# A change to a kernel

A Trainium2 kernel in Tile. Each change is traced through the code before it is run; then its result is given, and at the end why.

## The inputs

From the reference program:

~~~python
D_MODEL = 1024
BATCH = 1
SEQ = 256
DEPTH = 1
HEAD_DIM = 64
N_BRANCH = 4
BRANCH_WIDTH = D_MODEL // 2
SWA_HEADS = BRANCH_WIDTH // HEAD_DIM
SWA_KV_HEADS = SWA_HEADS // 4
SWA_WINDOW = 128
SWA_BLOCK = 128
CONV_CH = BRANCH_WIDTH
CONV_WIDTH = 31
FOX_HEADS = BRANCH_WIDTH // HEAD_DIM
FOX_QBLOCK = 128
FOX_FGATE_BIAS = 3.0
MOBA_HEADS = BRANCH_WIDTH // HEAD_DIM
MOBA_BLOCK = 256
MOBA_TOPK = 3
MOBA_QCHUNK = 128
D_FF = 2816
FFN_CONV_WIDTH = 3
REL_BUCKETS = 32
REL_MAX_DIST = 128
N_BIAS_HEADS = SWA_HEADS + MOBA_HEADS
EPS = 1e-6
NEG = -1e30
IN_SIZES = (
    SWA_HEADS * HEAD_DIM, SWA_KV_HEADS * HEAD_DIM, SWA_KV_HEADS * HEAD_DIM,
    2 * CONV_CH,
    FOX_HEADS * HEAD_DIM, FOX_HEADS * HEAD_DIM, FOX_HEADS * HEAD_DIM, FOX_HEADS,
    MOBA_HEADS * HEAD_DIM, MOBA_HEADS * HEAD_DIM, MOBA_HEADS * HEAD_DIM,
    N_BRANCH * D_MODEL,
)
D_IN = sum(IN_SIZES)
IN_SPLITS = tuple(int(s) for s in np.cumsum(IN_SIZES)[:-1])
CHUNK = 64
Q_BLOCK = 128
X_HEADS = 4
def setup_inputs(seed=0):
    out = dict(first_inputs(seed))
    for name, value in second_inputs(seed + 1).items():
        if name != "x":
            out[name + "_2"] = value
    return out
def setup_inputs(seed=0):
    import zlib
    import numpy as np
    out = dict(_drawn_inputs(seed))
    spreads = {}
    factors = {'sinks': 3.907,
     'lambda_k2_2': 3.256,
     'xattn_norm_g_2': 5.12,
     'mem_norm_g_2': 5.295,
     'b_gu_2': 47.185,
     'b_down_2': 54.216,
     'final_norm_g_2': 7.928,
     'ffn_norm_g_2': 6.332,
     'b_router_2': 8.0}
    for name, (base, spread) in spreads.items():
        noise = np.random.default_rng([zlib.crc32(name.encode()), seed]).standard_normal(out[name].shape)
        drawn = base * np.exp(spread * noise) if base else spread * noise
        out[name] = __import__('jax').numpy.asarray(drawn.astype(out[name].dtype))
    for name, factor in factors.items():
        out[name] = (out[name] * factor).astype(out[name].dtype)
    return out
~~~

## The kernel

This version passes the check below. Parts that the changes do not touch are left out, as marked.

~~~python
import math
from contextlib import ExitStack, contextmanager
import numpy as np
import concourse.bass as bass
import concourse.tile as tile
from concourse import mybir
from concourse._compat import with_exitstack
from concourse.masks import make_identity
F32 = mybir.dt.float32
F32R = mybir.dt.float32r
BF16 = mybir.dt.bfloat16
I32 = mybir.dt.int32
# ... lines 13 to 16 left out
PSUM = bass.MemoryType.PSUM
NEG = -1e30
P = 128
T = 256
D = 1024
DFF = 2816
NFC = DFF // P
NE = 32
TOPK = 4
CAP = 64
# ... lines 27 to 35 left out
def kernel_body(ctx: ExitStack, tc: tile.TileContext, A, out, probe=None, stop=None):
    nc = tc.nc
    V, S, G, PE = nc.vector, nc.scalar, nc.gpsimd, nc.tensor
    ld = nc.sync.dma_start
# ... lines 40 to 42 left out
    def pr(name, ap):
        if probe and name in probe:
            ld(probe[name], ap)
# ... lines 46 to 54 left out
    const = ctx.enter_context(tc.tile_pool(name="const", reuse_waits="tile", bufs=1))
# ... lines 56 to 63 left out
    small = b0.enter_context(tc.tile_pool(name="small0", reuse_waits="tile", bufs=2))
# ... lines 65 to 71 left out
    def ps(name, tag="mm"):
        return pst["pool"].tile([P, 512], F32, tag=tag, name=name, bufs=pst["tags"][tag])
    psum_phase("b1", mm=3, sc=2, tr=2, y=1)
    ident = const.tile([P, P], F32, name="ident")
    make_identity(nc, ident)
# ... lines 77 to 82 left out
    wr = pn.tile([P, 8, NE], F32, name="wr")
# ... lines 84 to 87 left out
    def warm(n, tag):
        pw = ps(f"warm{rawc[0]}", tag)
        rawc[0] += 1
        for _ in range(n):
            PE.matmul(pw[:, :P], nhalf[:, 0:1].to_broadcast([P, P]), nhalf[:, 0:1].to_broadcast([P, P]),
# ... lines 93 to 95 left out
    x_t = const.tile([P, 2, D], F32, name="x_t")
    for b in range(2):
        ld(x_t[:, b, :], A["x"][0, b * P:(b + 1) * P, :])
    def rows(dst, r0, ap, n):
        with nc.allow_non_contiguous_dma(reason="vectors of 4 KB"):
            ld(dst[r0:r0 + n, :], ap)
    vec = {}
# ... lines 103 to 109 left out
    def finish_vecs(v, pool=None):
        name, items, rt = v
        n = sum(k for _, _, k in items)
        pt = ps(f"{name}_ps", "tr")
        PE.transpose(pt[:, :n], rt[:n, :], ident[:n, :n])
# ... lines 115 to 117 left out
        for nm, ap, k in items:
            r0 = r - 4 if nm == "ffn" and nm in vec else r
            vec[nm] = ct[:, r0:r + k]
# ... lines 121 to 128 left out
    ld(sinkb[:, 0, :], A["sinks"].broadcast_to([P, 8]))
    bfb = small.tile([P, 8], F32, name="bfb", bufs=1)
    ld(bfb, A["b_fgate"].broadcast_to([P, 8]))
    rbt = small.tile([16, 32], F32, name="rbt", bufs=1)
    with nc.allow_non_contiguous_dma(reason="512 numbers"):
        ld(rbt, A["rel_bias"].rearrange("b h -> h b"))
    def raw_tile(shape, pieces):
        rawc[0] += 1
        t = rawp.tile(shape, F32, tag="raw", name=f"raw{rawc[0]}")
        for dst, src in pieces(t):
            last["R"] = ld(dst, src)
# ... lines 140 to 168 left out
    def f_units(w, col0, n, nk=8):
        for c in range(0, n, 2):
            m = min(2, n - c)
            t = raw_tile([P, nk, m * P], lambda t: [(t, kview(w, slice(col0 + c * P, col0 + (c + m) * P)))])
# ... lines 173 to 182 left out
    def dense_steps(act, w, col0, n, nk, evac, tag="mm"):
        po = [ps(f"dt{rawc[0]}_{b}", tag) for b in range(2)]
# ... lines 185 to 194 left out
    def dense_t(*args, **kw):
        for _ in dense_steps(*args, **kw):
# ... lines 197 to 204 left out
        return small.tile([P, 2, 2], F32, tag="ss", name=f"{name}_ss", bufs=2)
# ... lines 206 to 210 left out
    def half(h):
        return slice(h * 512, (h + 1) * 512)
# ... lines 213 to 217 left out
        return small.tile([P, 2], F32, tag="rs2", name=f"{name}_r", bufs=2)
    def scaled(xs, src, r):
        for h in range(2):
            for b in range(2):
                V.tensor_scalar(xs[:, b, half(h)], src[:, b, half(h)], r[:, b:b + 1], None, op0=ALU.mult)
    def f_pair(pool, name, tags=("ahi", "alo"), bufs=1):
        return tuple(pool.tile([P, 8, T], F32R, tag=t, name=f"{name}_{q}", bufs=bufs) for t, q in zip(tags, "hl"))
    def every(n, c):
        f = n * P * (c // n) + c % n
        return slice(f, f + n * P - n + 1, n)
    def turn(src, c2, name, pstag, diag=None, n=1):
        pt = ps(f"{name}_t{c2}", pstag)
        for i in range(2):
            for b in range(2):
                o, x = pt[:, i * T + b * P:i * T + (b + 1) * P], src[:, b, every(n, 2 * c2 + i)]
                if diag is None:
                    PE.transpose(o, x, ident)
# ... lines 235 to 237 left out
    def to_f(dst, src, g, name, part=(0, 1, 2, 3), pstag="tr", diag=None):
# ... lines 239 to 249 left out
    for b in range(2):
        for h in range(2):
            sq(ss, xs[:, b, half(h)], x_t[:, b, half(h)], h, b, V if h else S)
    r = rstd2(ss, 1e-6, small_r("h1"))
    dg = xs[:, :, :P]
    for b in range(2):
        V.tensor_scalar(dg[:, b, :], ident, r[:, b:b + 1], None, op0=ALU.mult)
    hact = f_pair(pn, "h1")
    h1_last = {"V": to_f(hact, x_t, vec["ln1"], "h1", diag=dg)}
# ... lines 259 to 261 left out
    def rel_bias():
        frev = p1.tile([16, NJ], F32, tag="xln", name="frev")
        starts = bucket_starts()
        for b in range(32):
            j0, j1 = T - starts[b + 1], T - starts[b]
            G.tensor_copy(frev[:, j0:j1], rbt[:, b:b + 1].to_broadcast([16, j1 - j0]))
# ... lines 268 to 270 left out
    def scr_steps():
        with behind({"R": last["R"]}):
            ld(scr1, frev)
        yield
        with behind({"R": last["R"]}):
            ld(scr, scr1.unsqueeze(1).to_broadcast([16, P, NJ]))
        yield
    def toeplitz(name, h0):
        t = pn.tile([P, 8, T], F32, tag="t8", name=name, bufs=2)
        with behind({"R": last["R"]}):
            ld(t, bass.AP(tensor=scr.tensor, offset=h0 * P * NJ + P - 1,
# ... lines 282 to 286 left out
    def taps(c, on_v):
        def first():
            (V if on_v else G).tensor_scalar(convo[:, c, :], hconv[:, c, 0:T], vec["conv_w"][:, c:c + 1],
                                             vec["conv_b"][:, c:c + 1], op0=ALU.mult, op1=ALU.add)
        yield first
        for k in range(1, 31):
            def tap(k=k):
                w = vec["conv_w"][:, k * 4 + c:k * 4 + c + 1]
# ... lines 295 to 313 left out
    def ub_chunks():
        nonlocal frev, scr_step
        for c in range(0, 4, 1):
            t = raw_tile([P, 8, 2, P], lambda t: [
                (t[:, :, 0, :], kview(w_in, slice(768 + c * P, 768 + (c + 1) * P))),
                (t[:, :, 1, :], kview(w_in, slice(1280 + c * P, 1280 + (c + 1) * P)))])
# ... lines 320 to 332 left out
            if c == 1:
                finish_vecs(v1, small)
                V.tensor_scalar(vec["conv_w"], vec["conv_w"], 0.5, None, op0=ALU.mult)
# ... lines 336 to 346 left out
    for g0, g1 in ((0, 388), (388, 774), (774, 1160)):
        n = g1 - g0
        po = [ps(f"tg{g0}_{b}") for b in range(2)]
# ... lines 350 to 383 left out
    def swa_qk():
        t = pn.tile([P, 5, T], F32, tag="k8", name="swaqk", bufs=2)
        tr = [raw_tile([P, 8, 2, P], lambda t_: [
            (t_[:, :, 0, :], kview(w_in, slice(h * P, (h + 1) * P))),
            (t_[:, :, 1, :], kview(w_in, slice((h + 2) * P, (h + 3) * P)))]) for h in range(2)]
        for c in range(4):
            h, o = divmod(c, 2)
            u = split(tr[h][:, :, :, o * 64:(o + 1) * 64], [P, 8, 2, 64])
# ... lines 392 to 402 left out
    def attention(name, qk, kchunk, vcol, bias, sink=None, extra=None, cq=None):
        yh = p1.tile([P, 4, T], F32R, tag="yh", name=f"{name}_yh", bufs=3)
        yl = p1.tile([P, 4, T], F32R, tag="yl", name=f"{name}_yl", bufs=3)
        for p in range(4):
# ... lines 407 to 441 left out
            for j in range(2):
                ptr = ps(f"{name}t{p}{j}", "tr")
                for b in (1, 0):
# ... lines 445 to 447 left out
                    for s in range(b + 1):
                        o = (b if s == 0 else 2) * P
                        PE.transpose(ptr[:, o:o + P], pm[:, s * P:(s + 1) * P], ident)
# ... lines 451 to 472 left out
    v5 = load_vecs("v5", [("attn", r128(A["attn_norm_g_2"]), 8), ("xattn", r128(A["xattn_norm_g_2"]), 8),
                     ("memn", r128(A["mem_norm_g_2"]), 8), *(("ffn", A["ffn_norm_g_2"].rearrange("o (k p j) -> (o k) p j", p=P, j=2)[:, :, j], 4) for j in range(2)),
# ... lines 475 to 485 left out
    V.tensor_scalar(ab, ab, 1.0, None, op0=ALU.add)
    S.activation(lg, ab, AF.Ln)
    V.tensor_scalar(y0, y0, 0.0, None, op0=ALU.min)
    V.tensor_sub(nlf, lg, y0)
    cps = ps("cps", "tr")
# ... lines 491 to 500 left out
    for q in range(3):
        rows_ = slice(32 * q, 32 * q + 8)
        G.tensor_copy(pick[rows_, :], ident[rows_, rows_])
        for b in range(2):
            G.tensor_copy(nlr[:, b, rows_], nlf[:, b * 8:(b + 1) * 8])
    crp = ps("crp", "tr")
# ... lines 507 to 516 left out
    def fox_extra(sc, p, j, b):
        h = 2 * p + j
        n = (b + 1) * P
        PE.matmul(sc[:, :n], pick[:72, h:h + 1].to_broadcast([72, P]), crow[:72, :n], start=False, stop=True)
# ... lines 521 to 528 left out
    def gate_proj(n, y, first):
        gu = f_units(w_in, 4872 + n * D, 8)
        wb = A["w_br"][0, n]
        for d2 in range(4):
            cols = slice(d2 * T, (d2 + 1) * T)
            for i in range(2):
                d = 2 * d2 + i
                u = next(gu)
                pg = ps(f"g{n}_{d}")
                mm3_f(pg[:, :T], u, hact, 8)
                tg = small.tile([P, T], F32, tag="th", name=f"tg{n}_{d}")
                S.activation(tg, pg[:, :T], AF.Tanh, scale=0.5, bias=vec["b_gate"][:, n * 8 + d:n * 8 + d + 1])
# ... lines 541 to 550 left out
                pp = ps(f"p{n}_{d}")
# ... lines 552 to 561 left out
    for nm in ("fw0", "fw1", "fw2", "fb"):
        V.tensor_scalar(vec[nm][:, :NFC], vec[nm][:, :NFC], 0.5, None, op0=ALU.mult)
    V.tensor_scalar(vec["subln"], vec["subln"], 1.0 - LAM_INIT, None, op0=ALU.mult)
    V.tensor_mul(vec["fgattn"], vec["fgattn"], vec["attn"])
    V.tensor_scalar(vec["b_gate"], vec["b_gate"], 0.5, None, op0=ALU.mult)
    V.tensor_scalar(vec["cln_g"], vec["cln_g"], 0.5, None, op0=ALU.mult)
    V.tensor_scalar(vec["cln_b"], vec["cln_b"], 0.5, None, op0=ALU.mult)
# ... lines 569 to 571 left out
    for b in range(2):
        pt = ps(f"cl{b}", "tr")
        for c in range(4):
            PE.transpose(pt[:, c * P:(c + 1) * P], convo[:, c, b * P:(b + 1) * P], ident)
        bs = small.tile([P, 6], F32, tag="bs", name=f"bs{b}")
        mv = small.tile([P, 2], F32, tag="mv", name=f"mv{b}")
        V.bn_stats(out=bs, in_=pt)
        V.bn_aggr(out=mv, in_=bs)
# ... lines 580 to 583 left out
    for c in range(4):
        pt = ps(f"clt{c}", "tr")
        for b in range(2):
            PE.transpose(pt[:, b * P:(b + 1) * P], xln[:, b, c * P:(c + 1) * P], ident)
        hb = small.tile([P, T], F32, tag="hb", name=f"hb{c}")
        S.activation(hb, pt[:, :T], AF.Identity, scale=vec["cln_g"][:, c:c + 1], bias=vec["cln_b"][:, c:c + 1])
        th = small.tile([P, T], F32, tag="th", name=f"clth{c}")
        S.activation(th, hb, AF.Tanh)
        V.scalar_tensor_tensor(hb, th, 1.0, hb, op0=ALU.add, op1=ALU.mult)
# ... lines 593 to 596 left out
    for b in range(2):
        ld(mem_t[:, b, :], A["mem_2"][0, b * P:(b + 1) * P, :])
    mj = p1.tile([P, D], F32, tag="convo", name="mj")
    ss = sums("hm")
    for b in range(2):
        for h in range(2):
            sq(ss, mj[:, half(h)], mem_t[:, b, half(h)], h, b, V if h else S)
    scaled(mem_t, mem_t, rstd2(ss, 1e-5, small_r("hm")))
    hm = f_pair(pn, "hm", ("t8", "t8"), 2)
    to_f(hm, mem_t, vec["memn"], "hm")
# ... lines 607 to 621 left out
    def go(g, n=99):
        for _ in range(n):
# ... lines 624 to 632 left out
    def add_x(h, ss, junk=None):
        def f(b, po):
            V.tensor_add(x_t[:, b, half(h)], po, x_t[:, b, half(h)])
            sq(ss, ps(f"jk{rawc[0]}", "y") if junk is None else junk[:, b, half(h)], x_t[:, b, half(h)], h, b)
# ... lines 637 to 641 left out
    scaled(xs, x_t, rstd2(ss, 1e-6, small_r("h2")))
    pr("xm", x_t)
# ... lines 644 to 647 left out
    psum_phase("b2", mm=3, da=4, tr=1)
    b2 = ctx.enter_context(ExitStack())
    p2 = b2.enter_context(tc.tile_pool(name="b2", reuse_waits="tile", bufs=1))
    small = b2.enter_context(tc.tile_pool(name="small2", reuse_waits="tile", bufs=2))
    h2 = f_pair(pn, "h2")
    to_f(h2, xs, vec["ln2"], "h2", pstag="da")
    go(mem_v(0))
    gb = p2.tile([P, D], F32, name="fg")
    ldc(gb, A["final_g"].unsqueeze(0).broadcast_to([P, D]))
# ... lines 657 to 666 left out
    def rotary_and_lambda():
# ... lines 668 to 675 left out
        V.tensor_tensor(ang, posf.unsqueeze(2).to_broadcast([P, 2, 8]), frq.unsqueeze(1).to_broadcast([P, 2, 8]),
# ... lines 677 to 682 left out
        ang2 = ang.unsqueeze(1).to_broadcast([P, 2, 2, 8])
# ... lines 684 to 686 left out
        V.tensor_scalar(kk, kk, MAGIC, None, op0=ALU.add)
        V.tensor_scalar(kk, kk, MAGIC, None, op0=ALU.subtract)
# ... lines 689 to 707 left out
    brt = const.tile([P, NE], F32, name="brt")
    iota_s = const.tile([P, CAP], F32, name="iota_s")
    stri = const.tile([P, T], BF16, name="stri")
    bgu = const.tile([P, 16, NE], F32, name="bgu")
    def expert_constants():
        ld(wr.rearrange("p (k j) e -> p k (j e)", j=2), A["w_router_2"][0].rearrange("(k p j) e -> p k (j e)", p=P, j=2))
        ld(brt, A["b_router_2"].broadcast_to([P, NE]))
        G.iota(iota_s, pattern=[[1, CAP]], base=1, channel_multiplier=0, allow_small_or_imprecise_dtypes=True)
        V.tensor_copy(stri[:, P:], tri[:, P:])
        V.tensor_sub(stri[:, :P], tri[:, :P], ident)
        bg_raw = p2.tile([NE, 2 * D], F32, name="bg_raw")
        ld(bg_raw, A["b_gu_2"][0])
        pt = ps("bgu_ps", "tr")
        for c in range(16):
            PE.transpose(pt[:, c * NE:(c + 1) * NE], bg_raw[:, every(4, c)], ident[:NE, :NE])
# ... lines 723 to 726 left out
    def ff_conv(u, cc, name):
        po = ps(name)
        mm3_f(po[:, :T], u, h2, 8)
        o = small.tile([P, T], F32, tag="ffu", name=name + "o", bufs=4)
        last["S"] = S.activation(o, po[:, :T], AF.Identity, scale=vec["fw2"][:, cc:cc + 1],
                                 bias=vec["fb"][:, cc:cc + 1])
        for tap, sh in (("fw1", 1), ("fw0", 2)):
            last["V"] = V.scalar_tensor_tensor(o[:, sh:], po[:, :T - sh], vec[tap][:, cc:cc + 1], o[:, sh:],
                                               op0=ALU.mult, op1=ALU.add)
        return o
    def ff_down(c, act, wd):
        for h in range(2):
            for b in range(2):
                mm3_t(dacc[h][b], (act[0][:, :, b * P:(b + 1) * P], act[1][:, :, b * P:(b + 1) * P]), 0,
                      (wd[0][:, :, h * 512:(h + 1) * 512], wd[1][:, :, h * 512:(h + 1) * 512]), 0,
# ... lines 742 to 763 left out
        V.scalar_tensor_tensor(g, th, 1.0, g, op0=ALU.add, op1=ALU.mult)
# ... lines 765 to 780 left out
    for h in range(2):
        for b in range(2):
            V.tensor_add(x_t[:, b, half(h)], dacc[h][b], x_t[:, b, half(h)])
            sq(ss, xs[:, b, half(h)], x_t[:, b, half(h)], h, b)
    psum_phase("b3", mm=3, sc=2, tr=2, y=1)
    h3 = f_pair(pn, "h3")
    lo_end = to_f(h3, x_t, vec["fgattn"], "h3", pstag="sc")
    go(units, 1)
    with behind({"V": lo_end}):
        for h in range(2):
            for b in range(2):
                V.scalar_tensor_tensor(xs[:, b, half(h)], xs[:, b, half(h)], 1.0, gb_2[:, half(h)], op0=ALU.mult,
# ... lines 793 to 799 left out
    for b in range(2):
        V.scalar_tensor_tensor(x_t[:, b, :], x_t[:, b, :], r1[:, b:b + 1], gb, op0=ALU.mult, op1=ALU.mult)
    pr("x1", x_t)
    b2.close()
    if stopped("ffn"):
# ... lines 805 to 807 left out
    small = b3.enter_context(tc.tile_pool(name="small3", reuse_waits="tile", bufs=2))
# ... lines 809 to 811 left out
    ld(gu0[0], w_gu[0, :2 * P, :].rearrange("(p j) c -> p (j c)", j=2))
# ... lines 813 to 818 left out
    def pool_units():
        dg = small.tile([P, 2, P], F32, tag="dg", name="dg", bufs=1)
        for b in range(2):
            V.tensor_scalar(dg[:, b, :], ident, r12[:, b:b + 1], None, op0=ALU.mult)
# ... lines 823 to 833 left out
    def turn_qk(w):
        for c2 in range(2):
            pt = ps(f"qkt{w}{c2}", "tr")
            for i in range(2):
                for b in range(2):
                    c = w * 8 + (c2 * 2 + i) * 2
                    PE.transpose(pt[:, i * T + b * P:i * T + (b + 1) * P],
                                 qkt[:, b, c:c + 2, :].rearrange("p a d -> p (a d)"), ident)
            S.activation(qkT[:, w, c2 * 2:c2 * 2 + 2, :].rearrange("p a t -> p (a t)"), pt, AF.Copy,
                         scale=0.125 if w == 0 else 1.0)
    def ev_qk(w):
        def ev(b, po):
# ... lines 846 to 849 left out
            cb = cost[:, b, :].unsqueeze(1).to_broadcast([P, 8, 8])
            sb = sint[:, b, :].unsqueeze(1).to_broadcast([P, 8, 8])
# ... lines 852 to 877 left out
        V.tensor_tensor_reduce(out=nl[:, :n], in0=sc, in1=mask, scale=-1.0, scalar=3.0e38,
                               op0=ALU.add, op1=ALU.min, accum_out=nm)
# ... lines 880 to 882 left out
    hd = [dict() for _ in range(4)]
# ... lines 884 to 907 left out
    def d_turn(h):
        ptr = ps(f"dt{h}", "tr")
        for b in (1, 0):
            for s in range(b + 1):
                o = (b if s == 0 else 2) * P
                PE.transpose(ptr[:, o:o + P], hd[h]["p"][0, b][:, s * P:(s + 1) * P], ident)
# ... lines 914 to 917 left out
        po = ps(f"do{h}", "y")
# ... lines 919 to 932 left out
    def d_out(h):
        pt = ps(f"dot{h}", "tr")
        for b in range(2):
            PE.transpose(pt[:, b * P:(b + 1) * P], hd[h]["oj"][:, b * P:(b + 1) * P], ident)
        hilo(mix[0][:, 4 + h, :], mix[1][:, 4 + h, :], pt[:, :T], scale=vec["subln"])
# ... lines 938 to 955 left out
    def pool_out():
        wp_raw = raw_tile([P, 4, P], lambda t: [(t, A["w_pool_2"][0].rearrange("g c d -> c g d"))])
        wp = split(wp_raw, [P, 4, P])
        for g_ in range(4):
# ... lines 960 to 964 left out
            hilo(mix[0][:, g_, :], mix[1][:, g_, :], po[:, :T], scale=vec["pscale"][:, g_:g_ + 1])
# ... lines 966 to 1004 left out
    to_f(h4, x_t, vec["xattn"], "h4", part=(0, 1))
    go(wo)
    r4 = rstd2(ss, 1e-5, const.tile([P, 2], F32, name="r4"))
    pr("x2", x_t)
# ... lines 1009 to 1013 left out
    small = b4.enter_context(tc.tile_pool(name="small4", reuse_waits="tile", bufs=2))
# ... lines 1015 to 1020 left out
        po = ps(f"cq{c}")
# ... lines 1022 to 1026 left out
    for c, u, po in first:
        mm3_f(po[:, :T], part_k(u, 0, 4), part_k(h4, 0, 4), 4, last=False)
    to_f(h4, x_t, vec["xattn"], "h4", part=(2, 3))
    for c, u, po in first:
# ... lines 1031 to 1050 left out
    def c_turn(h):
        ptr = ps(f"ct{h}", "tr")
        for b in range(2):
            for s in range(2):
                PE.transpose(ptr[:, s * T + b * P:s * T + (b + 1) * P], hd[h]["p"][b][:, s * P:(s + 1) * P], ident)
# ... lines 1056 to 1091 left out
    def ffn_g(c):
        i = 4 * (c % 2) + c // 2
        return vec["ffn"][:, i:i + 1]
    def router_turn(part):
        for c2 in part:
            pt = turn(x_t, c2, "mt", "tr", n=2)
# ... lines 1098 to 1105 left out
    go(wo)
    router_turn((2, 3))
    pr("x3", x_t)
    rlg = [ps(f"rlg{b}", tag) for b, tag in enumerate(("y", "sc"))]
    for k in range(8):
        for b in range(2):
            PE.matmul(rlg[b][:, :NE], hT[:, k, b * P:(b + 1) * P], wr[:, k, :], start=k == 0, stop=k == 7)
    rm = rstd2(ss, 1e-5, const.tile([P, 2], F32, name="rm"))
    lg = const.tile([P, 2, NE], F32, name="lg_")
    for b in range(2):
        last["V"] = V.scalar_tensor_tensor(lg[:, b, :], rlg[b][:, :NE], rm[:, b:b + 1], brt,
                                           op0=ALU.mult, op1=ALU.add)
    b4.close()
    if stopped("cross"):
        return
    be.close()
    bs_.close()
    br_.close()
    psum_phase("moe", acc=4, mm=2, tr=1, y=1)
    mp = ctx.enter_context(tc.tile_pool(name="moe", reuse_waits="tile", bufs=1))
    small = ctx.enter_context(tc.tile_pool(name="msmall", reuse_waits="tile", bufs=2))
    slots = {c: ctx.enter_context(tc.tile_pool(name=f"raw_{c}", reuse_waits="tile", bufs=1))
             for c in sorted(set(SLOTS) - set("x"))}
    slots["x"] = rawx
    acc = [[ps(f"acc{b}{h}", "acc") for h in range(2)] for b in range(2)]
    ident_b = mp.tile([P, P], BF16, name="ident_b")
    G.tensor_copy(ident_b, ident)
    def seed(b):
        for h in range(2):
            PE.matmul(acc[b][h], ident, x_t[:, b, half(h)], start=True, stop=False)
    t8 = small.tile([P, 2, 8], F32, tag="t8s", name="t8s", bufs=1)
    lx = small.tile([P, D], F32, tag="gs", name="lx", bufs=1)[:, :2 * NE].rearrange("p (b e) -> p b e", b=2)
    st_ = small.tile([P, 2, 4], F32, tag="st_", name="st_", bufs=1)
    selb = mp.tile([P, 2, NE], BF16, name="selb")
    gate = mp.tile([P, 2, NE], F32, name="gate")
    for b in range(2):
        V.max(out=t8[:, b, :], in_=lg[:, b, :])
    V.tensor_scalar(st_[:, :, 0:1], t8[:, :, 0:1], -1.0, None, op0=ALU.mult)
    V.memset(t8[:, :, TOPK:], 3.0e38)
    for b in range(2):
        V.match_replace(out=lx[:, b, :], in_to_replace=t8[:, b, :], in_values=lg[:, b, :], imm_value=-3.0e38)
    with nc.allow_low_precision(reason="0 or 1"):
        V.tensor_tensor(selb, lx, lg, op=ALU.not_equal)
    seed(0)
    pos_ps = ps("pos_ps", "y")
    PE.matmul(pos_ps[:, 0:NE], stri[:, :P], selb[:, 0, :], start=True, stop=True)
    PE.matmul(pos_ps[:, NE:2 * NE], stri[:, P:], selb[:, 0, :], start=True, stop=False)
    PE.matmul(pos_ps[:, NE:2 * NE], stri[:, :P], selb[:, 1, :], start=False, stop=True)
    pos1 = mp.tile([P, 2, NE], F32, name="pos1")
    V.scalar_tensor_tensor(pos1.rearrange("p b e -> p (b e)"), pos_ps[:, :2 * NE], 1.0,
                           selb.rearrange("p b e -> p (b e)"), op0=ALU.add, op1=ALU.mult)
    def gates():
        for b in range(2):
            S.activation(lx[:, b, :], lg[:, b, :], AF.Exp, bias=st_[:, b, 0:1])
            V.scalar_tensor_tensor(gate[:, b, :], lx[:, b, :], 1.0, selb[:, b, :], op0=ALU.mult, op1=ALU.mult,
                                   accum_out=st_[:, b, 1:2])
        V.reciprocal(st_[:, :, 2:3], st_[:, :, 1:2])
        for b in range(2):
            V.tensor_scalar(gate[:, b, :], gate[:, b, :], st_[:, b, 2:3], None, op0=ALU.mult)
        gateh = small.tile([P, 2, GR, CAP], F32, tag="SX", name="gateh", bufs=1).rearrange(
            "p b o s -> p (b o s)")[:, :2 * NE].rearrange("p (b e) -> p b e", b=2)
        V.tensor_scalar(gateh, gate, 0.5, None, op0=ALU.mult)
        rest = lx
        with nc.allow_low_precision(reason="three parts carry the 24 bits"):
            V.tensor_copy(gate3[:, :, :, 0], gateh)
            V.tensor_sub(rest, gateh, gate3[:, :, :, 0])
            V.tensor_copy(gate3[:, :, :, 1], rest)
            V.tensor_sub(gate3[:, :, :, 2], rest, gate3[:, :, :, 1])
    gate3 = mp.tile([P, 2, NE, 3], BF16, name="gate3")
    cnt_i = mp.tile([P, NE + 1], I32, name="cnt_i")
    def counts():
        cnt_ps = ps("cnt_ps", "tr")
        PE.matmul(cnt_ps[:, 0:NE], stri[:, P:], selb[:, 0, :], start=True, stop=False)
        PE.matmul(cnt_ps[:, 0:NE], stri[:, P:], selb[:, 1, :], start=False, stop=True)
        cmax = small.tile([P, 1], F32, tag="cmax", name="cmax", bufs=1)
        V.tensor_copy(cnt_i[:, 0:NE], cnt_ps[:, 0:NE])
        V.reduce_max(out=cmax, in_=cnt_ps[:, 0:NE], axis=AX.X)
        V.tensor_copy(cnt_i[:, NE:NE + 1], cmax)
    yh, yl, sT = (mp.tile([P, w], F32R, name=t) for t, w in (("yh", 512), ("yl", 512), ("sT", T)))
    u_ = mp.tile([P, 2, 4, CAP], F32, name="u_")
    bd = {}
    def load_b_down():
# ... lines 1188 to 1207 stand in the diff
        for b in range(2):
            pos = pos_cols[:, b, :].unsqueeze(2).unsqueeze(3).to_broadcast([P, n, 2, CAP])
            V.tensor_tensor(s_[:, b], io, pos, op=ALU.is_equal)
        return s_
    def norm_hot(pos_cols, n, name):
        s_ = small.tile([P, 2, n, CAP], F32, tag="SX", name=f"SX{name}", bufs=1)
        for b in range(2):
            for o in range(n):
                last["V"] = V.tensor_scalar(s_[:, b, o, :], iota_s, pos_cols[:, b, o:o + 1], rm[:, b:b + 1],
                                            op0=ALU.is_equal, op1=ALU.mult)
        return s_
    def turn_slots(s_, g3, name):
        pt = ps(f"st{name}", "tr")
        for b in range(2):
            sd = s_[:, b].rearrange("p q s -> p (q s)")
            PE.matmul(pt[:, b * P:(b + 1) * P], sd, ident_b, start=True, stop=True)
            PE.matmul(pt[:, T + 3 * b:T + 3 * b + 3], sd, g3[:, b], start=True, stop=True)
        S.copy(sT, pt[:, :T])
        gs_ = small.tile([P, 1], F32, tag="gslot", name=f"gslot{name}")
        V.tensor_reduce(out=gs_, in_=pt[:, T:T + 6], axis=AX.X, op=ALU.add)
        return gs_
    def gather(s_, n, name, xg=None):
        if xg is None:
            xg = small.tile([P, 8, n * CAP], F32, tag="xg", name=f"xg{name}", bufs=1)
        def chunk(c, on_v=False, tag="tr"):
            po = ps(f"xg{name}_{c}", tag)
            for b in range(2):
                PE.matmul(po[:, :n * CAP], x_t[:, b, every(2, c)], s_[:, b].rearrange("p o s -> p (o s)"),
                          start=b == 0, stop=b == 1)
            if on_v:
# ... lines 1238 to 1244 stand in the diff
        pool = slots[SLOTS[slot[0] % len(SLOTS)]]
        slot[0] += 1
        return pool.tile([P, 4 * D], F32, tag="raw", name=f"raw{rawc[0]}")
    def in_turn(t, src):
        if "D" in last and slot[0] < 17:
            with behind({"D": last["D"]}):
                last["D"] = ld(t, src)
        else:
            last["D"] = ld(t, src)
    def piece(src, m, t, n):
        in_turn(t, src[n * m * P:n * (m + 1) * P, :].rearrange("(p j) c -> p (j c)", j=n))
        return t.rearrange("p (j c) -> p j c", j=n)
    def load_gu(src, ahead=()):
        w = [t.rearrange("p (j c) -> p j c", j=2) for t in ahead]
        return (w + [piece(src, m, slot_tile(), 2) for m in range(len(w), 4)]).__getitem__
    def load_dn(src, parts=False):
        w = [piece(src, m, slot_tile(), 4) for m in range(2 - parts)]
        if parts:
            t = slot_tile().rearrange("p (j c) -> p j c", j=4)
            for a, b in ((0, 2), (2, 3), (3, 4)):
                ld(t[:, a:b, :], src[4 * P:8 * P, :].rearrange("(p j) c -> p j c", j=4)[:, a:b, :])
            w.append(t)
        return w.__getitem__
    def gu_product(wt, xg, col, name, between=None):
        pgu = [ps(f"gu{name}_{n}") for n in range(2)]
        for k in range(8):
            for f in (between or {}).get(k, ()):
                f()
            if k % 2 == 0:
                w = wt(k // 2)
            for n in range(2):
                for cg in range(2):
                    PE.matmul(pgu[n][cg * CAP:(cg + 1) * CAP, :], xg[:, k, col:col + CAP],
                              w[:, k % 2, cg * D + n * 512:cg * D + (n + 1) * 512], start=k == 0, stop=k == 7)
        return pgu
    def gu_out(pgu, name, gs=None):
        if gs is None:
            gs = small.tile([P, D], F32, tag="gs", name=f"gs{name}", bufs=1)
        for n in range(2):
# ... lines 1284 to 1291 stand in the diff
            g_, t_ = (gs[:, 512 * h + 256 * i:512 * h + 256 * (i + 1)].rearrange("p (c s) -> p c s", c=4)
                      for i in range(2))
            u = u_[:, h]
            V.tensor_tensor(g_, pv[:, :, 0, :],
                            bcol[:, 4 * h:4 * h + 4].unsqueeze(2).to_broadcast([P, 4, CAP]), op=ALU.add)
            V.tensor_tensor(u, pv[:, :, 1, :],
                            bcol[:, 8 + 4 * h:12 + 4 * h].unsqueeze(2).to_broadcast([P, 4, CAP]), op=ALU.add)
            V.tensor_scalar(g_, g_, 7.0, None, op0=ALU.min)
            V.tensor_scalar(u, u, 7.0, -7.0, op0=ALU.min, op1=ALU.max)
            S.activation(t_, g_, AF.Tanh, scale=0.851)
# ... lines 1302 to 1312 stand in the diff
                w = wt(k // 4)
            for cg in range(2):
                PE.matmul(po[cg * CAP:(cg + 1) * CAP, :], u_[:, k // 4, k % 4, :],
                          w[:, k % 4, cg * 512:(cg + 1) * 512], start=k == 0, stop=k == 7)
        hilo(yh, yl, po, scale=gslot() if callable(gslot) else gslot)
    def scatter(stop=False, after=None):
        for b in range(2):
            for y in (yh, yl):
                for h in range(2):
                    rows_ = slice(h * CAP, (h + 1) * CAP)
                    PE.matmul(acc[b][h], sT[rows_, b * P:(b + 1) * P], y[rows_, :], start=False,
                              stop=stop and y is yl)
            if after:
                after(b)
    GR = 2
    EOVER = NE - 3
    e0, e1 = NE - 2, NE - 1
# ... lines 1330 to 1337 stand in the diff
        w = load_gu(w_gu[e], () if e else gu0)
        pgu = gu_product(w, st["xg"], (e % GR) * CAP, f"e{e}", between)
# ... lines 1340 to 1346 stand in the diff
    gs = front(0, first)
    with behind({"V": last["V"]}):
        gates()
    def overflow():
        wsl = [slot_tile() for _ in range(2)]
        oxg = st["keep"][:, D:D + D // 2].rearrange("p (c s) -> p c s", c=8)
        most = nc.values_load(cnt_i[0:1, NE:NE + 1], min_val=0, max_val=T)
        with tc.If(most > CAP):
            with tc.For_i(0, NE, 1) as e:
                ne = nc.values_load(cnt_i[0:1, bass.ds(e, 1)], min_val=0, max_val=T)
                with tc.If(ne > CAP):
                    pc = small.tile([P, 2, 1], F32, tag="pc", name="pc", bufs=1)
                    gc = small.tile([P, 2, 3], BF16, tag="gc", name="gc", bufs=1)
                    bc = small.tile([P, 16], F32, tag="bc", name="bc", bufs=1)
                    V.tensor_copy(pc, pos1[:, :, bass.ds(e, 1)])
                    V.tensor_copy(gc, gate3[:, :, bass.ds(e, 1), :].rearrange("p b o q -> p b (o q)"))
                    V.tensor_copy(bc, bgu[:, :, bass.ds(e, 1)].rearrange("p c o -> p (c o)"))
                    def by_turns(src, n):
# ... lines 1365 to 1371 stand in the diff
                        wd = w_dn2[bass.ds(e, 1)].rearrange("o k c -> (o k) c")
                        g0 = gu_out(gu_product(by_turns(wg, 2), oxg, 0, f"o{blk}",
                                               {k: [lambda k=k: chunk(k)] for k in range(8)}), f"o{blk}")
                        make = swiglu(g0, bc, f"o{blk}")
                        make(0)
                        make(1)
                        dn_product(by_turns(wd, 4), gslot, f"o{blk}")
                        scatter()
# ... lines 1380 to 1386 stand in the diff
        wd = load_dn(w_dn2[e])
        if e == 15:
            load_b_down()
        if e == EOVER:
            wg1 = load_gu(w_gu[e1])
# ... lines 1392 to 1401 stand in the diff
    gb2 = work[:, D:2 * D]
    for h in range(2):
        pt = ps(f"gb2_{h}")
        for c in range(4):
            PE.matmul(pt[:, c * P:(c + 1) * P], vec["last"][:, 4 * h + c:4 * h + c + 1].to_broadcast([P, P]), ident,
                      start=True, stop=True)
        S.copy(gb2[:, half(h)], pt)
    make = swiglu(gs, bgu[:, :, e0], f"e{e0}")
    make(0)
    slots_of(e0)
    gs = gu_out(gu_product(wg1, st["xg"], (e1 % GR) * CAP, f"e{e1}", {1: [lambda: make(1)]}), f"e{e1}")
    u1 = slot_tile()[:, :2 * 4 * CAP].rearrange("p (h c s) -> p h c s", h=2, c=4)
    make1 = swiglu(gs, bgu[:, :, e1], f"e{e1}", u1)
    dn_product(wd0, st["gslot", e0], f"e{e0}", between={2: [lambda: make1(0)], 4: [lambda: make1(1)]})
    dn_product(wd1, lambda: st["gslot", e1], f"e{e1}", u_=u1, tag="mm",
               between={2: [scatter], 4: [lambda: slots_of(e1)]})
    ssl = mp.tile([P, 3, 2], F32, name="ssl")
    junk = x_t[:, 0, :]
    outs = (work[:, :D], x_t[:, 1, :])
    def finish(b):
        for h in range(2):
            sq(ssl, junk[:, half(h)], acc[b][h], h, b)
            V.tensor_tensor(outs[b][:, half(1 - h)], acc[b][1 - h], gb2[:, half(1 - h)], op=ALU.mult)
        r = ssl[:, 2, b:b + 1]
        V.scalar_tensor_tensor(r, ssl[:, 0, b:b + 1], 1e-5, ssl[:, 1, b:b + 1], op0=ALU.add, op1=ALU.add)
        G.tensor_tensor(r, r, nhalf[:, :1], op=ALU.pow)
        for h in range(2):
            o = outs[b][:, half(h)]
            if b and h:
                S.activation(o, o, AF.Copy, scale=r)
            else:
                V.tensor_scalar(o, o, r, None, op0=ALU.mult)
            ld(out[0, b * P:(b + 1) * P, half(h)], o)
    scatter(True, finish)
_INS = ['x', 'ln1_g', 'w_in', 'b_gate', 'b_fgate', 'sinks', 'conv_w', 'conv_b', 'conv_ln_g', 'conv_ln_b', 'w_br',
        'w_out', 'ln2_g', 'w_up', 'ffn_conv_w', 'ffn_conv_b', 'w_down', 'rel_bias', 'final_g', 'positions_2',
        'mem_2', 'attn_norm_g_2', 'w_in_2', 'w_pool_2', 'pool_scale_2', 'lambda_q1_2', 'lambda_k1_2',
        'lambda_q2_2', 'lambda_k2_2', 'subln_g_2', 'w_out_2', 'xattn_norm_g_2', 'mem_norm_g_2', 'w_cq_2',
        'w_ckv_2', 'w_co_2', 'ffn_norm_g_2', 'w_router_2', 'b_router_2', 'w_gu_2', 'b_gu_2', 'w_down_2',
        'b_down_2', 'final_norm_g_2']
def kernel(**inputs):
    import numpy as _np
    import concourse.bacc as _bacc
    import concourse.tile as _tile
    from concourse import mybir as _mybir
    from concourse.bass_utils import run_bass_kernel_spmd as _run
    nc = _bacc.Bacc("TRN2", target_bir_lowering=False, num_devices=1,
                     dynamic_dma_scratch_size=1024)
    arrays, aps = {}, {}
    for name in _INS:
        a = _np.ascontiguousarray(inputs[name])
        arrays[f"in_{name}_dram"] = a
        aps[name] = nc.dram_tensor(f"in_{name}_dram", a.shape, _mybir.dt.from_np(a.dtype),
                                   kind="ExternalInput").ap()
    o = nc.dram_tensor("out_0_dram", (1, T, D), F32, kind="ExternalOutput").ap()
    with _tile.TileContext(nc) as tc:
        kernel_body(tc, aps, o)
    r = _run(nc, [arrays], core_ids=[0])
    return r.results[0]["out_0_dram"]
~~~

## The check

Each version is built for the chip and then run in the instruction-level simulator with its race detector on. The run must end, and the outputs must be finite and agree with the reference within bounds. A version can fail by a data race, a semaphore race, a deadlock, NaN or inf, wrong values, a read of memory that it has not written, or a refusal by the build. The simulator fills memory that was never written with NaN and refuses most reads of bytes that still belong to an earlier tile. Tile gives a tile its slot at its first write; tiles of one tag take their slots in the order in which the code first writes them, while other ready work may be reordered; a deadlock over slots is found when the kernel is built.

## Change 1, to the kernel above

~~~diff
--- before.py
+++ after.py
@@ -1188,20 +1188,23 @@
         bd["t"] = slot_tile()
         for q in range(4):
             ld(bd["t"][q * NE:(q + 1) * NE, :256], A["b_down_2"][0, :, q * 256:(q + 1) * 256])
-    def add_b_down(odd):
+    def gates_down():
         g4 = small.tile([P, 2, 4, NE], F32, tag="SX", name="g4", bufs=1)
         V.tensor_copy(g4, gate.unsqueeze(2).to_broadcast([P, 2, 4, NE]))
-        bd4, gT = bd["t"][:, :256], bd["t"][:, 256:512]
+        gT = bd["t"][:, 256:512]
         pt = ps("gT_ps", "tr")
         for b in range(2):
             PE.transpose(pt[:, b * P:(b + 1) * P], g4[:, b].rearrange("p q e -> p (q e)"), ident)
         V.tensor_copy(gT, pt[:, :T])
-        for b in range(2):
-            for h in range(2):
-                q = 2 * h + odd
-                rows_ = slice(q * NE, (q + 1) * NE)
-                PE.matmul(acc[b][h][:, odd * 256:(odd + 1) * 256], gT[rows_, b * P:(b + 1) * P], bd4[rows_, :],
-                          start=False, stop=False, tile_position=(q * NE, 0))
+    def add_b_down():
+        bd4, gT = bd["t"][:, :256], bd["t"][:, 256:512]
+        for odd in range(2):
+            for b in range(2):
+                for h in range(2):
+                    q = 2 * h + odd
+                    rows_ = slice(q * NE, (q + 1) * NE)
+                    PE.matmul(acc[b][h][:, odd * 256:(odd + 1) * 256], gT[rows_, b * P:(b + 1) * P], bd4[rows_, :],
+                              start=False, stop=False, tile_position=(q * NE, 0))
     def one_hot(pos_cols, n, name):
         s_ = small.tile([P, 2, n, 2, CAP], BF16, tag="S_", name=f"S{name}", bufs=1)
         io = iota_s.unsqueeze(1).unsqueeze(1).to_broadcast([P, n, 2, CAP])
@@ -1238,7 +1241,18 @@
                 V.tensor_scalar(xg[:, c, :], po[:, :n * CAP], ffn_g(c), None, op0=ALU.mult)
             else:
                 S.activation(xg[:, c, :], po[:, :n * CAP], AF.Copy, scale=ffn_g(c))
-        return xg, chunk
+        def four(h, tag="tr"):
+            po = ps(f"xg{name}_h{h}", tag)
+            w = n * CAP
+            for i in range(4):
+                for b in range(2):
+                    PE.matmul(po[:, i * w:(i + 1) * w], x_t[:, b, every(2, 4 * h + i)],
+                              s_[:, b].rearrange("p o s -> p (o s)"), start=b == 0, stop=b == 1)
+            gains = vec["ffn"].rearrange("p (j k) -> p k j", j=2)[:, 2 * h:2 * h + 2, :]
+            V.tensor_tensor(xg[:, 4 * h:4 * h + 4, :].rearrange("p (k j) s -> p k j s", j=2),
+                            po[:, :4 * w].rearrange("p (k j s) -> p k j s", k=2, j=2),
+                            gains.unsqueeze(3).to_broadcast([P, 2, 2, w]), op=ALU.mult)
+        return xg, chunk, four
     slot = [len(gu0)]
     def slot_tile():
         rawc[0] += 1
@@ -1284,8 +1298,8 @@
             S.copy(gs[:, n * 512:(n + 1) * 512], pgu[n])
         return gs
     def swiglu(gs, bcol, name, u_=u_):
-        def make(h):
-            pt = ps(f"gt{name}_{h}", "tr")
+        def make(h, tag="tr"):
+            pt = ps(f"gt{name}_{h}", tag)
             for c in range(4):
                 PE.transpose(pt[:, c * P:(c + 1) * P], gs[:, every(4, 4 * h + c)], ident)
             pv = pt.rearrange("p (c q s) -> p c q s", c=4, q=2)
@@ -1302,11 +1316,9 @@
             V.scalar_tensor_tensor(u, u, 1.0, g_, op0=ALU.add, op1=ALU.mult)
             V.scalar_tensor_tensor(u, t_, 1.0, u, op0=ALU.add, op1=ALU.mult)
         return make
-    def dn_product(wt, gslot, name, chunk=None, u_=u_, tag="y", between=None):
+    def dn_product(wt, gslot, name, u_=u_, tag="y", between=None):
         po = ps(f"dn{name}", tag)
         for k in range(8):
-            if chunk:
-                chunk(k, True)
             for f in (between or {}).get(k, ()):
                 f()
             if k % 4 == 0:
@@ -1330,8 +1342,8 @@
     st = {}
     def group(g):
         pos_cols = pos1[:, :, g * GR:(g + 1) * GR]
-        st["xg"], chunk = gather(norm_hot(pos_cols, GR, f"g{g}"), GR, f"g{g}")
-        return chunk
+        st["xg"], *how = gather(norm_hot(pos_cols, GR, f"g{g}"), GR, f"g{g}")
+        return how
     def front(e, between):
         if e == EOVER + 1:
             st["keep"] = slot_tile()
@@ -1340,7 +1352,7 @@
         return gu_out(pgu, f"e{e}", st["keep"][:, :D] if e == EOVER + 1 else None)
     def slots_of(e):
         st["gslot", e] = turn_slots(one_hot(pos1[:, :, e:e + 1], 1, f"e{e}")[:, :, 0], gate3[:, :, e, :], f"e{e}")
-    chunk = group(0)
+    chunk, _ = group(0)
     first = {k: [lambda k=k: chunk(k + 1, k % 2 == 0, ("tr", "y")[(k + 1) % 2])] for k in range(1, 7)}
     first[0] = [lambda: chunk(0), lambda: chunk(1, True, "y")]
     first[1].append(lambda: seed(1))
@@ -1365,7 +1377,7 @@
                         return lambda m: piece(src, m, wsl[m % 2], n)
                     for blk in range(1, T // CAP):
                         V.tensor_scalar(pc, pc, float(CAP), None, op0=ALU.subtract)
-                        _, chunk = gather(norm_hot(pc, 1, f"o{blk}"), 1, f"o{blk}", oxg)
+                        _, chunk, _ = gather(norm_hot(pc, 1, f"o{blk}"), 1, f"o{blk}", oxg)
                         s_ = one_hot(pc, 1, f"o{blk}")
                         gslot = turn_slots(s_[:, :, 0], gc, f"o{blk}")
                         wg = w_gu[bass.ds(e, 1)].rearrange("o k c -> (o k) c")
@@ -1380,7 +1392,7 @@
     for e in range(NE - 2):
         make = swiglu(gs, bgu[:, :, e], f"e{e}")
         make(0)
-        between = {1: [lambda: make(1)], 4: [lambda: slots_of(e)]}
+        between = {1: [lambda: make(1, "y")], 4: [lambda: slots_of(e)]}
         if e and e - 1 != EOVER:
             between[3] = [scatter]
         gs = front(e + 1, between)
@@ -1392,10 +1404,13 @@
             wd0, wd1 = load_dn(w_dn2[e0]), load_dn(w_dn2[e1], parts=True)
         if e == 2:
             counts()
-        chunk = group(e // GR + 1) if e % GR == 0 else None
-        dn_product(wd, st["gslot", e], f"e{e}", chunk)
-        if e in (15, 16):
-            add_b_down(e - 15)
+        between = {}
+        if e % GR == 0:
+            _, four = group(e // GR + 1)
+            between = {0: [lambda: four(0)], 4: [lambda: four(1)]}
+        if e == 15:
+            between = {4: [gates_down], 6: [add_b_down]}
+        dn_product(wd, st["gslot", e], f"e{e}", between=between)
     scatter()
     overflow()
     work = slot_tile()
~~~

### Trace

1. The hunks, in order.
- `add_b_down(odd)` is split into `gates_down` (`g4` in tag "SX", `gT_ps` in "tr", `gT` = `bd["t"][:, 256:512]`) and `add_b_down()`, which now issues both `odd` halves, eight row-tiled matmuls into `acc[b][h]`.
- `gather` also returns `four(h)`: eight matmuls into one "tr" bank, then one `V.tensor_tensor` into `xg[:, 4h:4h+4, :]` with a view `gains` of `vec["ffn"]`.
- `make` takes a PSUM tag.
- `dn_product` loses `chunk`.
- `group`, `group(0)` and the overflow `gather` unpack three values.
- `make(1, "y")` moves a transpose tile into tag "y" (bufs 1).
- The loop calls `four(0)`, `four(1)` at k = 0, 4 of `dn_product` for even e, and `gates_down`, `add_b_down` at k = 4, 6 for e = 15.

2. Does `four` fit its bank and keep its groups apart? In the loop n = GR = 2, so w = 128 and `po[:, i*w:(i+1)*w]` covers columns 0-127 up to 384-511: 512 fp32, one bank. For each i the b = 0 matmul has `start`, and the b = 1 matmul follows before i+1 begins. The Trainium skill, "PSUM — Partial Sum Buffer", states that a `first_mm` clears the bank's bits and leaves the data. Group i is finished when i+1 clears, so columns 0-383 survive for the read. All eight use K = 128, one full row tile.

3. Do the gains match `ffn_g`? `ffn_g(c)` takes column `4 * (c % 2) + c // 2`. `vec["ffn"]` has 8 columns, since the second "ffn" item sets `r0 = r - 4`. The view `p (j k) -> p k j`, j = 2, gives gains[k, j] = column 4j + k. Chunk c = 4h + i with i = 2k' + j has c % 2 = j and c // 2 = 2h + k', and the slice `2h:2h+2` supplies k = 2h + k'. For c = 5: h = 1, k' = 0, j = 1, column 4 + 2 = 6, and `ffn_g(5)` = 4 + 2 = 6. For c = 7 both give 7. The operation has one PSUM input, one SBUF input and an SBUF fp32 output, each with three free dims.

4. Is `xg` overwritten too early? `xg` has tag "xg", bufs 1. At e = 0, `front(1)` has issued all reads of group 0's `xg` before `group(1)` and `four(0)`, so the new tile waits for readers that precede it on TensorE. At e = 28, `group(15)` serves e0 = 30 and e1 = 31. The lambdas capture `four` and run inside the same trip's `dn_product`. `gu_product` of expert e + 2, called in trip e + 1, reads all eight chunks after `four(1)` has been issued.

5. Does "tr" (one slot) cycle? In trip e the order is `gt_0`, `st` (from `slots_of`), `cnt_ps` at e = 2, then `xg_h0`, `xg_h1` for even e, or `gT_ps` at e = 15. Each has a VectorE or ScalarE reader whose inputs were produced earlier. `xg_h1` waits for the `tensor_tensor` on `xg_h0`, which waits on matmuls issued at k = 0 or earlier. No reader needs a later tile.

6. Does "y" cycle? The order is `dn{e-1}`, `gt{e}_1`, `dn{e}`. `gt{e}_1` is written at k = 1 of `front(e+1)` and waits for `hilo(yh, yl, po, ...)` of e-1. That `hilo` waits for `scatter` of e-2, which was issued one trip earlier. The readers of `gt{e}_1` write `g_` in `gs` and `u_[:, 1]`, after the matmuls of `dn{e-1}`. `dn{e}` needs `u_[:, 1]` from k = 4 and takes the slot once the two `tensor_tensor` reads of `pv` finish. At e = 0 the earlier "y" tiles are `pos_ps` and the `first` chunks, all read before. The chain runs forward in program order.

7. `gates_down` at e = 15. 15 is odd, so no `four` is displaced. `load_b_down()` runs earlier in that trip and fills `bd["t"][q*NE:(q+1)*NE, :256]` for q = 0..3, all 128 partitions. `g4` takes "SX" after the `norm_hot` tile of e = 14, whose last readers are the matmuls of `four(1)`. `gT` is written by `V.tensor_copy(gT, pt[:, :T])` before `add_b_down` reads it under the same slice. The slot of `bd["t"]` is now released one trip sooner.

8. `add_b_down` run by hand, with `tile_position=(q * NE, 0)`, K = 32, 128 output partitions:
- odd 0: acc[0][0] q0 columns 0-255; acc[0][1] q2; acc[1][0] q0; acc[1][1] q2.
- odd 1: acc[0][0] q1 columns 256-511; acc[0][1] q3; acc[1][0] q1; acc[1][1] q3.
Each `acc[b][h]` is one bank. Each now receives writes from two different row tiles: q0 and q1 for h = 0, q2 and q3 for h = 1. Both writes cover all four quadrants.

9. Is that pair ordered? The Trainium skill, "PSUM — Partial Sum Buffer", states that different row tiles cannot use one bank at the same time and that software must synchronise them. It reports error 1004 for two such writes into one bank and quadrant. Under Tile two TensorE instructions get queue order only, which does not cover writes across row tiles. The printed lines hold no wait, no `behind` and no manual dependency between matmul 1 (q0) and matmul 5 (q1). Both read `gT` and `bd4`, which are ready before the first of them. Their columns are disjoint, so no data passes between them either.

10. Do the three matmuls between them separate the pair? The Trainium skill, "TensorE: Matmul & The Clock Gate", states that matmuls start and end in program order, but that those on distinct row groups run concurrently, starting about 4 ns apart. Matmul 3 reuses q0 and matmul 4 reuses q2, so some serialisation occurs. Consider acc[1][1]: matmul 4 (q2) and matmul 8 (q3). Matmuls 5 to 8 use q1 and q3 only, row groups that matmuls 1 to 4 leave free. Matmul 5 (q1, acc[0][0]) and matmul 6 (q3, acc[0][1]) can start while 3 and 4 stream. Matmuls 7 and 8 follow 5 and 6 on their row groups, which is timing and not a wait. No full-array matmul or semaphore stands inside the eight. Before the change, odd 0 and odd 1 sat a whole trip apart, with full-array products and cross-engine waits between them. That separation is what the hunk removes.

11. The neighbours. Before and after the eight stand the `dn` matmuls of k = 5 and k = 6 into the "y" bank, a different bank. The next `acc` writes come from `scatter`, at k = 3 of the next `front`, after full-K matmuls. The accumulation bits were set by `seed` over all 512 columns, so `start=False` adds. The open `dn` group is in another bank and keeps its bits.

12. The remainder. `overflow` uses only `chunk`, and `make(0)`, `make(1)` default to "tr". The tail calls pass `between`, `u_` and `tag` by keyword, so dropping `chunk` shifts no argument. No tile grows.

13. Weighing. Indices, slots and written bytes close in steps 2 to 7. The one open fault is steps 8 to 10: two row tiles write one PSUM bank with only queue order between them. The spacing of four instructions may hide it in time, but no printed line orders the pair. The forecast is a PSUM bank conflict at e = 15, first on `acc[0][0]` between q0 and q1.

Verdict before the run: it fails with a data race (chance of passing: 42 in 100).

### Result

The version failed with a data race.

~~~text
PsumBankConflict: PSUM bank conflict (core 0): PE WRITE(acc00_8463) and the earlier PE WRITE(acc00_8463) both use PSUM bank 0, partitions 0-31, and nothing orders them: the earlier instruction is PE instruction #6159 and engine PE is only synchronized with PE instructions through #6146. PSUM collision: two Tensor Engine matmuls from different row tiles (stationary operands at SBUF partitions 0 and 32, tiling mode 32x128) write the same PSUM bank quadrant (partitions 0-127 and 0-127) without ordering. The PE array runs different row tiles of one tiling mode concurrently; on trn2 this is NRT error 1004 (PSUM_COLLISION) at 4 or more fp32 columns per matmul and silently wrong sums at 1-2 columns.
Prior Instruction I-10579 :  PE Matmult wait:S[DMAHW3_49]>=560 out=[dt.float32@acc00_8463_set:[[512, 128], [1, 256]]] in=[dt.float32@raw446_10555_set:[[4096, 32], [1, 256]], dt.float32@raw446_10555_set+256:[[4096, 32], [1, 128]]] start_tensor_calc=False stop_tensor_calc=False tile_size=(32, 128) tile_position=(0, 0) 
Current Instruction I-10583 :  PE Matmult wait:S[DMAHW4_49]>=560 out=[dt.float32@acc00_8463_set+256:[[512, 128], [1, 256]]] in=[dt.float32@raw446_10555_set+131072:[[4096, 32], [1, 256]], dt.float32@raw446_10555_set+131328:[[4096, 32], [1, 128]]] start_tensor_calc=False stop_tensor_calc=False tile_size=(32, 128) tile_position=(32, 0) 
~~~

## Trying a fix

Steps 8 to 10 name this fault: I-10579, tile position (0, 0), and I-10583, (32, 0), are matmuls 1 and 5 on `acc[0][0]`, and PE is synchronized only through #6146, before #6159. The halves need a completed wait between them, so odd 1 returns to trip 16; `gates_down` stays single.

~~~diff
--- before.py
+++ after.py
@@ -1197,13 +1197,12 @@
             PE.transpose(pt[:, b * P:(b + 1) * P], g4[:, b].rearrange("p q e -> p (q e)"), ident)
         V.tensor_copy(gT, pt[:, :T])
-    def add_b_down():
+    def add_b_down(odd):
         bd4, gT = bd["t"][:, :256], bd["t"][:, 256:512]
-        for odd in range(2):
-            for b in range(2):
-                for h in range(2):
-                    q = 2 * h + odd
-                    rows_ = slice(q * NE, (q + 1) * NE)
-                    PE.matmul(acc[b][h][:, odd * 256:(odd + 1) * 256], gT[rows_, b * P:(b + 1) * P], bd4[rows_, :],
-                              start=False, stop=False, tile_position=(q * NE, 0))
+        for b in range(2):
+            for h in range(2):
+                q = 2 * h + odd
+                rows_ = slice(q * NE, (q + 1) * NE)
+                PE.matmul(acc[b][h][:, odd * 256:(odd + 1) * 256], gT[rows_, b * P:(b + 1) * P], bd4[rows_, :],
+                          start=False, stop=False, tile_position=(q * NE, 0))
     def one_hot(pos_cols, n, name):
         s_ = small.tile([P, 2, n, 2, CAP], BF16, tag="S_", name=f"S{name}", bufs=1)
@@ -1410,5 +1409,7 @@
             between = {0: [lambda: four(0)], 4: [lambda: four(1)]}
         if e == 15:
-            between = {4: [gates_down], 6: [add_b_down]}
+            between = {4: [gates_down], 6: [lambda: add_b_down(0)]}
+        if e == 16:
+            between[6] = [lambda: add_b_down(1)]
         dn_product(wd, st["gslot", e], f"e{e}", between=between)
     scatter()
~~~

Within one half the four matmuls use four banks. Before odd 1, the `scatter` in `front(17)` waits for `hilo` of `dn15`, whose k = 7 matmuls follow odd 0 in queue order, so PE has seen odd 0 complete. `bd["t"]` lives into trip 16 as in the passing kernel, and no tile is added. What remains is a fault that the first one hid, in `four`. Chance of passing: 88 in 100.

The patched version passed the check.

The pass confirms that a trip between the halves orders them for the checker; the patched version was not run on a chip. The patch cures the fault with one `gates_down` kept. It gives up issuing both halves in trip 15 and the earlier release of `bd["t"]`. The `hilo` wait in the forecast rests partly on left-out lines. `four` and `make(1, "y")` passed with the rest; no run tested either alone.

## Why change 1 failed

The Trainium skill, "PSUM — Partial Sum Buffer", gives the deciding rule: two row tiles of one tiling mode must not write one bank quadrant without ordering, whatever the columns. The same matmul line stood in the passing kernel, where `add_b_down(e - 15)` put a trip between the halves, with TensorE waiting on work that followed later matmuls. On a chip the skill page reports error 1004 when such writes overlap; whether this pair, with three matmuls between, overlaps there was not tried.

The trace in hindsight. Steps 8 to 10 decided it. Step 9 is unsupported in part: "Both read `gT` and `bd4`, which are ready before the first of them". The two read different rows of `bd4`, filled by separate loads, and the later one carries a DMA wait of its own. That wait does not order the two matmuls. For the same reason step 10 is false where it says "No full-array matmul or semaphore stands inside the eight": I-10583, the fifth of the eight, waits on a DMA semaphore. The runs settle step 13's doubt for the checker: a spacing of four instructions gives no ordering, and the patched version, with the halves a trip apart, passes. Step 1 miscounts in part: `chunk, _ = group(0)` unpacks two values, since `group` keeps `xg` in `st`; this played no part in the fault. Step 3's eight columns and step 6's `hilo` waits rested partly on left-out lines.

To carry over. When row-tiled matmuls from separate loop trips are merged into one run, list the PSUM bank, the quadrants and the `tile_position` of each. Writes from two row tiles of one tiling mode into one quadrant of a bank need a wait or an explicit drain between them, even at disjoint columns.
